# Pre-norm stage rescheduled: sum of squares moved from the vector engine to Pool, first half-tile split pulled into the preceding down projection

A Trainium2 kernel in raw Bass, reviewed for correctness before it was run.

## The reference

~~~python
import numpy as np
import jax, jax.numpy as jnp
from jax import lax
D_MODEL = 1024
BATCH = 1
SEQ = 512
DEPTH = 2
CHUNK = 64
HEAD_DIM = 64
ATTN_HEADS = 8
ATTN_KV_HEADS = 2
ATTN_GROUP = ATTN_HEADS // ATTN_KV_HEADS
WINDOW = 128
WINDOW_CHUNKS = WINDOW // CHUNK
HGRN_HEADS = 8
HGRN_K = 64
HGRN_V = 64
ATTN_WIDTH = ATTN_HEADS * HEAD_DIM
ATTN_KV_WIDTH = ATTN_KV_HEADS * HEAD_DIM
HGRN_KW = HGRN_HEADS * HGRN_K
HGRN_WIDTH = HGRN_HEADS * HGRN_V
MIX_WIDTH = ATTN_WIDTH + HGRN_WIDTH
IN_COLS = ATTN_WIDTH + 2 * ATTN_KV_WIDTH + 2 * HGRN_KW + 2 * HGRN_WIDTH
D_FF = 2816
REL_BUCKETS = 32
REL_MAX_DIST = 128
NORM_EPS = 1e-6
NEG_INF = -1e30
kernel_name = 'hymba_swa_sink_hgrn2_macaron_sandwich'
def rms_norm(x, gain):
    xf = x.astype(jnp.float32)
    y = xf * lax.rsqrt(jnp.mean(xf * xf, axis=-1, keepdims=True) + NORM_EPS)
    return (y * gain.astype(jnp.float32)).astype(x.dtype)
def swiglu(h, w_up, w_down):
    gate, up = jnp.split(h @ w_up, 2, axis=-1)
    return (jax.nn.silu(gate) * up) @ w_down
def t5_bucket(rel):
    nb = REL_BUCKETS // 2
    ret = (rel > 0).astype(np.int32) * nb
    n = np.abs(rel)
    max_exact = nb // 2
    large = max_exact + (np.log(np.maximum(n, 1) / max_exact) / np.log(REL_MAX_DIST / max_exact) * (nb - max_exact)).astype(np.int32)
    large = np.minimum(large, nb - 1)
    return ret + np.where(n < max_exact, n, large)
def sliding_window_sink_attention(q, k, v, sinks, rel_bias):
    b, s = q.shape[0], q.shape[1]
    nc = s // CHUNK
    qb = q.reshape(b, nc, CHUNK, ATTN_KV_HEADS, ATTN_GROUP, HEAD_DIM)
    def band(t):
        t = t.reshape(b, nc, CHUNK, ATTN_KV_HEADS, HEAD_DIM)
        tp = jnp.pad(t, ((0, 0), (WINDOW_CHUNKS - 1, 0), (0, 0), (0, 0), (0, 0)))
        return jnp.concatenate([tp[:, i:i + nc] for i in range(WINDOW_CHUNKS)], axis=2)
    kw, vw = band(k), band(v)
    logits = jnp.einsum('bnqhgd,bnkhd->bnhgqk', qb, kw).astype(jnp.float32) * (HEAD_DIM ** -0.5)
    q_pos = np.arange(CHUNK)[:, None] + (WINDOW_CHUNKS - 1) * CHUNK
    k_pos = np.arange(WINDOW_CHUNKS * CHUNK)[None, :]
    bucket = t5_bucket(k_pos - q_pos)
    bias = jnp.transpose(rel_bias[bucket], (2, 0, 1)).reshape(ATTN_KV_HEADS, ATTN_GROUP, CHUNK, WINDOW_CHUNKS * CHUNK)
    key_chunk = np.arange(nc)[:, None] - (WINDOW_CHUNKS - 1) + k_pos // CHUNK
    valid = key_chunk >= 0
    logits = jnp.where(valid[None, :, None, None, None, :], logits + bias.astype(jnp.float32), NEG_INF)
    sink = sinks.astype(jnp.float32).reshape(ATTN_KV_HEADS, ATTN_GROUP)[None, None, :, :, None, None]
    m = jnp.maximum(jnp.max(logits, axis=-1, keepdims=True), sink)
    p = jnp.exp(logits - m)
    probs = p / (jnp.sum(p, axis=-1, keepdims=True) + jnp.exp(sink - m))
    o = jnp.einsum('bnhgqk,bnkhd->bnqhgd', probs.astype(vw.dtype), vw)
    return o.reshape(b, s, ATTN_WIDTH)
def hgrn2_mixer(q, f, i, gate, lb, norm_gain, first_layer):
    b, s = q.shape[0], q.shape[1]
    nc = s // CHUNK
    qf = jax.nn.silu(q.astype(jnp.float32))
    ff = f.astype(jnp.float32)
    if first_layer:
        log_f = jax.nn.log_sigmoid(ff)
        kf = jax.nn.sigmoid(-ff)
    else:
        lbh = lb.astype(jnp.float32).reshape(HGRN_HEADS, HGRN_K)
        fg = lbh + (1.0 - lbh) * jax.nn.sigmoid(ff)
        log_f = jnp.log(fg)
        kf = 1.0 - fg
    def to_chunks(t, d):
        return t.reshape(b, nc, CHUNK, HGRN_HEADS, d).transpose(1, 0, 3, 2, 4)
    qc, kc, gc = to_chunks(qf, HGRN_K), to_chunks(kf, HGRN_K), to_chunks(log_f, HGRN_K)
    vc = to_chunks(i.astype(jnp.float32), HGRN_V)
    tri = np.tril(np.ones((CHUNK, CHUNK), dtype=bool))[:, :, None]
    def step(state, inp):
        qj, kj, vj, gj = inp
        bcum = jnp.cumsum(gj, axis=2)
        diff = bcum[:, :, :, None, :] - bcum[:, :, None, :, :]
        decay = jnp.where(tri, jnp.exp(jnp.where(tri, diff, 0.0)), 0.0)
        scores = jnp.einsum('bhjk,bhjik,bhik->bhji', qj, decay, kj)
        o = jnp.einsum('bhji,bhiv->bhjv', scores, vj) + jnp.einsum('bhjk,bhkv->bhjv', qj * jnp.exp(bcum), state)
        blast = bcum[:, :, -1:, :]
        new_state = jnp.exp(blast[:, :, 0, :, None]) * state + jnp.einsum('bhik,bhiv->bhkv', kj * jnp.exp(blast - bcum), vj)
        return new_state, o
    s0 = jnp.zeros((b, HGRN_HEADS, HGRN_K, HGRN_V), jnp.float32)
    _, oc = lax.scan(step, s0, (qc, kc, vc, gc))
    o = oc.transpose(1, 0, 3, 2, 4).reshape(b, s, HGRN_HEADS, HGRN_V)
    o = o * lax.rsqrt(jnp.mean(o * o, axis=-1, keepdims=True) + NORM_EPS)
    o = o * norm_gain.astype(jnp.float32).reshape(HGRN_HEADS, HGRN_V)
    o = o.reshape(b, s, HGRN_WIDTH) * jax.nn.silu(gate.astype(jnp.float32))
    return o.astype(gate.dtype)
def setup_inputs(seed: int = 0) -> dict:
    key = jax.random.key(seed)
    ks = jax.random.split(key, 12)
    f32 = jnp.float32
    x = jax.random.normal(ks[0], (BATCH, SEQ, D_MODEL), f32)
    norm_gains = 1.0 + 0.05 * jax.random.normal(ks[1], (DEPTH, 6, D_MODEL), f32)
    w_ffn_in = jax.random.normal(ks[2], (DEPTH, 2, D_MODEL, 2 * D_FF), f32) * D_MODEL ** -0.5
    w_ffn_out = jax.random.normal(ks[3], (DEPTH, 2, D_FF, D_MODEL), f32) * D_FF ** -0.5
    w_in = jax.random.normal(ks[4], (DEPTH, D_MODEL, IN_COLS), f32) * D_MODEL ** -0.5
    w_out = jax.random.normal(ks[5], (DEPTH, MIX_WIDTH, D_MODEL), f32) * MIX_WIDTH ** -0.5
    attn_sinks = 0.5 * jax.random.normal(ks[6], (DEPTH, ATTN_HEADS), f32)
    attn_out_gain = 1.0 + 0.05 * jax.random.normal(ks[7], (DEPTH, ATTN_WIDTH), f32)
    rel_bias = 0.5 * jax.random.normal(ks[8], (REL_BUCKETS, ATTN_HEADS), f32)
    hgrn_lb_logits = 0.5 * jax.random.normal(ks[9], (DEPTH, HGRN_KW), f32)
    hgrn_norm_gain = 1.0 + 0.05 * jax.random.normal(ks[10], (DEPTH, HGRN_WIDTH), f32)
    return {'x': x, 'norm_gains': norm_gains, 'w_ffn_in': w_ffn_in, 'w_ffn_out': w_ffn_out,
            'w_in': w_in, 'w_out': w_out, 'attn_sinks': attn_sinks, 'attn_out_gain': attn_out_gain,
            'rel_bias': rel_bias, 'hgrn_lb_logits': hgrn_lb_logits, 'hgrn_norm_gain': hgrn_norm_gain}
def reference(x, norm_gains, w_ffn_in, w_ffn_out, w_in, w_out, attn_sinks, attn_out_gain,
              rel_bias, hgrn_lb_logits, hgrn_norm_gain):
    b, s = x.shape[0], x.shape[1]
    lb_probs = jax.nn.softmax(hgrn_lb_logits.astype(jnp.float32), axis=0)
    lower_bounds = jnp.cumsum(lb_probs, axis=0) - lb_probs[0]
    splits = [ATTN_WIDTH, ATTN_WIDTH + ATTN_KV_WIDTH, ATTN_WIDTH + 2 * ATTN_KV_WIDTH,
              ATTN_WIDTH + 2 * ATTN_KV_WIDTH + HGRN_KW, ATTN_WIDTH + 2 * ATTN_KV_WIDTH + 2 * HGRN_KW,
              ATTN_WIDTH + 2 * ATTN_KV_WIDTH + 2 * HGRN_KW + HGRN_WIDTH]
    for layer in range(DEPTH):
        g = norm_gains[layer]
        h = rms_norm(x, g[0])
        x = x + 0.5 * rms_norm(swiglu(h, w_ffn_in[layer, 0], w_ffn_out[layer, 0]), g[1])
        h = rms_norm(x, g[2])
        proj = h @ w_in[layer]
        qa, ka, va, qh, fh, ih, gh = jnp.split(proj, splits, axis=-1)
        ya = sliding_window_sink_attention(
            qa.reshape(b, s, ATTN_HEADS, HEAD_DIM), ka.reshape(b, s, ATTN_KV_HEADS, HEAD_DIM),
            va.reshape(b, s, ATTN_KV_HEADS, HEAD_DIM), attn_sinks[layer], rel_bias)
        ya = rms_norm(ya, attn_out_gain[layer])
        yh = hgrn2_mixer(qh.reshape(b, s, HGRN_HEADS, HGRN_K), fh.reshape(b, s, HGRN_HEADS, HGRN_K),
                         ih.reshape(b, s, HGRN_HEADS, HGRN_V), gh, lower_bounds[layer],
                         hgrn_norm_gain[layer], layer == 0)
        y = jnp.concatenate([ya.astype(x.dtype), yh.astype(x.dtype)], axis=-1) @ w_out[layer]
        x = x + rms_norm(y, g[3])
        h = rms_norm(x, g[4])
        x = x + 0.5 * rms_norm(swiglu(h, w_ffn_in[layer, 1], w_ffn_out[layer, 1]), g[5])
    return x
_drawn_inputs = setup_inputs
def setup_inputs(seed=0):
    import zlib
    import numpy as np
    out = dict(_drawn_inputs(seed))
    spreads = {}
    factors = {'attn_sinks': 8.0}
    for name, (base, spread) in spreads.items():
        noise = np.random.default_rng([zlib.crc32(name.encode()), seed]).standard_normal(out[name].shape)
        drawn = base * np.exp(spread * noise) if base else spread * noise
        out[name] = __import__('jax').numpy.asarray(drawn.astype(out[name].dtype))
    for name, factor in factors.items():
        out[name] = (out[name] * factor).astype(out[name].dtype)
    return out
~~~

## The kernel before

This version passed the check below.

Parts that the change does not touch are left out, as marked.

~~~python
from contextlib import ExitStack
import numpy as np
import concourse.bass as bass
from concourse import mybir
from concourse.alu_op_type import AluOpType as ALU
ACT = mybir.ActivationFunctionType
F32 = mybir.dt.float32
F32R = mybir.dt.float32r
U32 = mybir.dt.uint32
AX_X = mybir.AxisListType.X
P = 128
DEPTH, SEQ, D_MODEL, D_FF = 2, 512, 1024, 2816
HEADS, HEAD_DIM, CHUNK = 8, 64, 64
WINDOW = 2 * CHUNK
KT = D_MODEL // P
FT = D_FF // P
NT = HEADS // 2
BUCKETS, REL_MAX_DIST = 32, 128
NORM_EPS = 1e-6
NEG_INF = -1e30
FG_MIN = 2.0 ** -63
HCHUNKS = SEQ // P
HALVES = [64, 32, 16, 8, 4, 2]
NLEV = len(HALVES)
STAGES = NLEV + 3
DD_SLOTS = 4
F, QA, Q, I = range(4)
SCORE_SETS = NLEV // 2 + 1
RELS = WINDOW + CHUNK - 1
RAW_SLOTS, SPLIT_SLOTS, PROJ_BANKS, SQ_SLOTS = 4, 2, 4, 2
TILES = 8
CW = TILES * P
DOWN_CHUNKS = -(-FT // TILES)
FFN_IN, FFN_OUT = 2 * FT, KT * DOWN_CHUNKS
KV_CHUNKS = 4
C_UP0 = 0
C_DOWN0 = C_UP0 + FFN_IN
C_KV = C_DOWN0 + FFN_OUT
C_GROUP0 = C_KV + KV_CHUNKS
C_GROUPS = C_GROUP0 + 4
C_OUT = C_GROUPS + 4 * NT
C_UP1 = C_OUT + KT
C_DOWN1 = C_UP1 + FFN_IN
LAYER_CHUNKS = C_DOWN1 + FFN_OUT
# ... lines 45 to 47 left out
J_KV = J_DOWN0 + KT
J_GROUP0 = J_KV + 2
J_GROUPS = J_GROUP0 + 4
J_OUT = J_GROUPS + 4 * NT
J_UP1 = J_OUT + KT
J_DOWN1 = J_UP1 + FFN_IN
LAYER_JOBS = J_DOWN1 + KT
HALF = SEQ // 2
HALVES_OF = [slice(0, HALF), slice(HALF, SEQ)]
XT = KT + 1
Q_PRE = [0, 16, 36]
Q_YA = 24
Q_POST = [8, 28, 44]
LAYER_SQ = 52
P_GAIN, P_YA, P_YH, P_LB, P_SINK = 0, 6 * KT, 6 * KT + NT, 6 * KT + 2 * NT, 6 * KT + 3 * NT
P_COLS = P_SINK + NT
# ... lines 64 to 80 left out
def build_program(nc, xT, stream, params, sinks, rel_bias, one_hot, masks, out):
    with ExitStack() as ctx:
        def sb(name, shape, dt=F32, scope=ctx):
            return scope.enter_context(nc.sbuf_tensor(name, shape, dt))
        def sem(name):
            return ctx.enter_context(nc.semaphore(name))
        X = sb("X", [P, KT, SEQ])
        HHI = sb("HHI", [P, KT, SEQ], F32R)
        HLO = sb("HLO", [P, KT, SEQ], F32R)
        RAW = sb("RAW", [P, RAW_SLOTS, CW])
        WHI = sb("WHI", [P, SPLIT_SLOTS, CW], F32R)
        WLO = sb("WLO", [P, SPLIT_SLOTS, CW], F32R)
        Y = sb("Y", [P, KT, SEQ])
        R = sb("R", [P, SEQ])
        RP = sb("RP", [P, SEQ])
        SS = sb("SS", [P, SEQ])
        SQ = sb("SQ", [P, SQ_SLOTS, SEQ])
        TMP = sb("TMP", [P, SEQ])
        UB = sb("UB", [P, SEQ])
# ... lines 100 to 114 left out
        with ExitStack() as ffn_scope:
            UHI = sb("UHI", [P, FT, SEQ], F32R, ffn_scope)
            ULO = sb("ULO", [P, FT, SEQ], F32R, ffn_scope)
# ... lines 118 to 120 left out
        KZ = sb("KZ", [P, NLEV, SEQ])
        QC = sb("QC", [P, NLEV, HCHUNKS, P // 2])
        SM = sb("SM", [P, 2, HCHUNKS, P])
        S = sb("S", [P, 8 * WINDOW + 8])
        PT = sb("PT", [P, 8, P])
        PROJ = sb("PROJ", [P, 4, SEQ])
        GATE = sb("GATE", [P, 4, SEQ])
        BC = sb("BC", [P, SEQ])
        KK = sb("KK", [P, SEQ])
        DD = sb("DD", [P, 4, SEQ])
        QB = sb("QB", [P, SEQ])
        KH = sb("KH", [P, SEQ])
        KHT = sb("KHT", [P, HCHUNKS, P])
        VTOK = sb("VTOK", [P, HCHUNKS, P])
        ST = sb("ST", [P, HCHUNKS - 1, HEAD_DIM])
        YR = sb("YR", [P, NT, SEQ])
        YSQ = sb("YSQ", [P, SEQ])
        Slog = S[:, 0:8 * WINDOW].rearrange("p (n k) -> p n k", n=8)
        Ssink = S[:, 8 * WINDOW:]
        SIGF, SIGNF, SIGQ, LF = (GATE[:, n, :] for n in range(4))
        bank = [ctx.enter_context(nc.psum_tensor(f"bank{n}", [P, SEQ], F32)) for n in range(8)]
        rel_scratch = nc.dram_tensor("rel_scratch", (CHUNK * HEADS * RELS,), F32, kind="Internal").ap()
# ... lines 143 to 216 left out
        def _(sp):
# ... lines 218 to 224 left out
            for n in range(RAW_SLOTS):
                sp.dma_start(X[:, 2 * n:2 * n + 2, :], xT[:, 2 * n:2 * n + 2, :]).then_inc(x_dma[n], 16)
                sp.dma_start(RAW[:, n, :], stream[n]).then_inc(w_dma[n], 16)
            sp.dma_start(mask_sb[:], masks).then_inc(mask_dma, 16)
# ... lines 229 to 231 left out
            for half in range(2):
# ... lines 233 to 235 left out
                sp.dma_start(bias[half * 64:half * 64 + 64, :, :], src).then_inc(setup_dma, 16)
            with sp.Fori(1, DEPTH * LAYER_CHUNKS // RAW_SLOTS) as i:
                for n in range(RAW_SLOTS):
                    sp.wait_ge(w_split, i * RAW_SLOTS + (n + 1))
                    sp.dma_start(RAW[:, n, :], stream[i * RAW_SLOTS + n]).then_inc(w_dma[n], 16)
            for k in range(KT):
                sp.wait_ge(x_ready, XT * (3 * DEPTH) + k + 1)
                sp.dma_start(out[:, k, :], X[:, k, :]).then_inc(stored, 16)
            sp.wait_ge(stored, 16 * KT)
        @block.gpsimd
        def _(pool):
            pool.memset(eps[:], NORM_EPS)
            pool.memset(ones[:], 1.0)
            pool.memset(block_ones[:], 0.0)
            pool.memset(ident[:], 0.0)
            pool.drain()
            for h in range(2):
                pool.memset(block_ones[64 * h:64 * h + 64, 64 * h:64 * h + 64], 1.0)
                pool.drain()
            pool.affine_select(out=ident[:], in_=ident[:], compare_op=ALU.not_equal, fill=1.0, base=0,
                               pattern=[[-1, P]], channel_multiplier=1)
            pool.drain()
            pool.memset(small[:, 2, 0:1], 0.0).then_inc(w_split, RAW_SLOTS)
            pool.memset(small[:, 2, 1:2], 0.0).then_inc(w_used, SPLIT_SLOTS)
            pool.memset(small[:, 2, 2:3], 0.0).then_inc(proj_free, PROJ_BANKS - 1)
            pool.memset(small[:, 2, 6:7], 0.0).then_inc(post_r, 2)
            pool.memset(small[:, 2, 3:4], 0.0).then_inc(sq_free, SQ_SLOTS)
            pool.memset(small[:, 2, 5:6], 0.0).then_inc(yh_r, 1)
            pool.memset(small[:, 2, 4:5], 0.0).then_inc(const_ready, 1)
            pool.memset(Y[:, KT // 2:, :], 0.0).then_inc(const_ready, 1)
            def split_lo(L, c, i=0, per=0, cols=CW):
                n = c % RAW_SLOTS
                pool.wait_ge(w_hi, L * LAYER_CHUNKS + i * per + (c + 1))
                pool.tensor_tensor(WLO[:, n % 2, 0:cols], RAW[:, n, 0:cols], WHI[:, n % 2, 0:cols], ALU.subtract)\
                    .then_inc(w_split, 1)
            def exponents(n, it):
                if n >= DD_SLOTS:
                    pool.wait_ge(staged, it * STAGES + (n - DD_SLOTS + 1))
                dst = DD[:, n % DD_SLOTS, :]
                if n == 1:
                    chunked = lambda a: a.rearrange("p (c j) -> p c j", c=HCHUNKS)
                    ins = pool.tensor_tensor(chunked(dst), chunked(BC[:]),
                                             chunked(BC[:])[:, :, P - 1:P].to_broadcast([P, HCHUNKS, P]), ALU.subtract)
                else:
                    m = HALVES[n - 2] if n < STAGES - 1 else 1
                    blocks = BC[:].rearrange("p (b j) -> p b j", j=2 * m)
                    ins = pool.tensor_tensor(dst.rearrange("p (b j) -> p b j", j=2 * m), blocks,
                                             blocks[:, :, m - 1:m].to_broadcast([P, SEQ // (2 * m), 2 * m]), ALU.subtract)
                ins.then_inc(exponent, 1)
            with pool.Fori(0, DEPTH) as L:
                with pool.Fori(0, C_GROUP0 // RAW_SLOTS) as i:
                    for n in range(RAW_SLOTS):
                        split_lo(L, n, i, RAW_SLOTS)
                for c in range(C_GROUP0, C_GROUPS + 2):
                    split_lo(L, c, cols=CW // 2 if c < C_GROUPS else CW)
                with pool.Fori(0, NT) as t:
                    it = L * NT + t
                    split_lo(L, C_GROUPS + 2, t, 4)
                    pool.wait_ge(bc_ready, it + 1)
                    for n in range(1, 6):
                        exponents(n, it)
                    split_lo(L, C_GROUPS + 3, t, 4)
                    for n in range(6, STAGES):
                        exponents(n, it)
                    split_lo(L, C_GROUPS + 4, t, 4)
                    split_lo(L, C_GROUPS + 5, t, 4)
                for c in range(C_OUT + 2, C_OUT + 4):
                    split_lo(L, c)
                with pool.Fori(0, (LAYER_CHUNKS - C_OUT - 4) // RAW_SLOTS) as i:
                    for n in range(RAW_SLOTS):
                        split_lo(L, C_OUT + 4 + n, i, RAW_SLOTS)
        @block.scalar
        def _(act):
            def split_hi(L, c, i=0, per=0, cols=CW):
                n = c % RAW_SLOTS
                assert per % RAW_SLOTS == 0
                act.wait_ge(w_dma[n], (L * (LAYER_CHUNKS // RAW_SLOTS) + i * (per // RAW_SLOTS) + (c // RAW_SLOTS + 1)) * 16)
                act.wait_ge(w_used, L * LAYER_CHUNKS + i * per + (c + 1))
                act.activation(WHI[:, n % 2, 0:cols], RAW[:, n, 0:cols], ACT.Copy).then_inc(w_hi, 1)
            def square(L, q, src):
                act.wait_ge(sq_free, L * LAYER_SQ + (q + 1))
                act.activation(SQ[:, q % 2, :], src, ACT.Square).then_inc(sq_done, 1)
            def rsqrt_mean(dst, src, count):
                act.activation(dst, src, ACT.Ln, scale=1.0 / count, bias=eps[:, 0:1])
                act.drain()
                return act.activation(dst, dst, ACT.Exp, scale=-0.5)
            def pre(L, s, c0, cols=CW):
                gain = cur[:, P_GAIN + 2 * s * KT:]
                if s == 0:
                    act.wait_ge(cur_ready, L + 1)
                for n, w in enumerate(HALVES_OF):
                    act.wait_ge(x_ready, (L * 3 + s) * XT + (n + 1))
                    act.activation(HHI[:, 0, w], X[:, 0, w], ACT.Copy, scale=gain[:, 0:1]).then_inc(h_hi, 1)
                for k in range(1, KT):
                    act.wait_ge(x_ready, (L * 3 + s) * XT + (k + 2))
                    act.activation(HHI[:, k, :], X[:, k, :], ACT.Copy, scale=gain[:, k:k + 1]).then_inc(h_hi, 1)
                    if k > 1:
                        square(L, Q_PRE[s] + k - 2, X[:, k - 2, :])
                    if k in (3, 5):
                        split_hi(L, c0 + (k + 1) // 2)
                for k in (KT - 2, KT - 1):
                    square(L, Q_PRE[s] + k, X[:, k, :])
                split_hi(L, c0 + 4, cols=cols)
                act.wait_ge(pre_sum, L * 3 + (s + 1))
                rsqrt_mean(R[:], bank[4][:], D_MODEL).then_inc(pre_r, 1)
            def down(L, s, c0, j0, per, tail_ahead=True, k_outer=False):
                def body(i, last):
                    for b in range(4):
                        for n in range(per):
                            if k_outer and i == 0:
                                if b == 0:
                                    split_hi(L, c0 + 5)
                            elif not (last and b == 3 and n >= per - (1 if tail_ahead else 2)):
                                split_hi(L, c0 + b * per + n + 2, i, 4 * per)
                        q = Q_POST[s] + b
                        if not (last and b == 3):
                            act.wait_ge(proj_free, L * LAYER_JOBS + i * 4 + (j0 + b + 1 + PROJ_BANKS))
                            act.wait_ge(sq_free, L * LAYER_SQ + i * 4 + (q + 1))
                            act.activation(SQ[:, q % 2, :], Y[:, i * 4 + b, :], ACT.Square).then_inc(sq_done, 1)
                body(0, False)
                body(1, True)
                q = Q_POST[s] + KT - 1
                first, second = HALVES_OF
                act.wait_ge(half_full, L * 3 + (s + 1))
                act.wait_ge(sq_free, L * LAYER_SQ + (q + 1))
                act.activation(SQ[:, q % 2, first], bank[5][:, 0:HALF], ACT.Square).then_inc(half_sq, 1)
                act.wait_ge(half_sum, L * 3 + (s + 1))
                rsqrt_mean(RP[:, first], bank[4][:, 0:HALF], D_MODEL).then_inc(post_r, 1)
                act.wait_ge(w_used, L * LAYER_CHUNKS + (c0 + KT * per + SPLIT_SLOTS))
                act.activation(SQ[:, q % 2, second], bank[6][:, 0:HALF], ACT.Square).then_inc(sq_done, 1)
                act.wait_ge(sq_free, L * LAYER_SQ + (q + 1 + SQ_SLOTS))
                rsqrt_mean(RP[:, second], bank[7][:, 0:HALF], D_MODEL).then_inc(post_r, 1)
                if tail_ahead:
                    split_hi(L, c0 + KT * per + 1)
            def ffn(L, s):
                c0, j0, c1, j1 = ((C_UP0, J_UP0, C_DOWN0, J_DOWN0), None, (C_UP1, J_UP1, C_DOWN1, J_DOWN1))[s]
                f = s // 2
                act.preload_act_table_set("natural_log_exp_and_others")
                pre(L, s, c0)
                act.preload_act_table_set("silu_and_others")
                def body(i, first):
                    for b in range(2):
                        n = (L * 2 + f) * FT + i * 2 + (b + 1)
                        if not first:
                            split_hi(L, c0 + 2 * b + 2, i, 4)
                            split_hi(L, c0 + 2 * b + 3, i, 4)
                        elif b == 0:
                            split_hi(L, c0 + 5)
                        act.wait_ge(proj_free, L * LAYER_JOBS + i * 4 + (j0 + 2 * b + 1 + PROJ_BANKS))
                        act.activation(TMP[:], TMP[:], ACT.Silu).then_inc(silu_ready, 1)
                        act.wait_ge(u_ready, n)
                        if first and b == 0:
                            act.wait_ge(setup_dma, 48)
                        u = UHI[:, b, :] if first else UHI[:, bass.ds(i * 2 + b, 1), :].rearrange("p a n -> p (a n)")
                        act.activation(u, UB[:], ACT.Copy).then_inc(u_hi, 1)
                body(0, True)
                with act.Fori(1, FT // 2) as i:
                    body(i, False)
                act.preload_act_table_set("natural_log_exp_and_others")
                down(L, s, c1, j1, DOWN_CHUNKS, tail_ahead=(s == 0))
            def mixer(L):
                pre(L, 1, C_KV, CW // 2)
                split_hi(L, C_KV + 5, cols=CW // 2)
                for c in range(C_GROUP0 + 2, C_GROUPS + 2):
                    split_hi(L, c, cols=CW // 2 if c < C_GROUPS else CW)
                for half in range(2):
                    act.wait_ge(vwin_full, L * 2 + (half + 1))
                    act.activation(vwin[:, 4 * half:4 * half + 4, :].rearrange("p a b -> p (a b)"), bank[6 + half][:],
                                   ACT.Copy).then_inc(vwin_ready, 1)
                with act.Fori(0, NT) as t:
                    it = L * NT + t
                    def ahead(n):
                        split_hi(L, C_GROUPS + n + 2, t, 4)
                    def decays(n):
                        dst = DD[:, n % DD_SLOTS, :]
                        if n > 0:
                            act.wait_ge(exponent, it * (STAGES - 1) + n)
                        if n == 0:
                            ins = act.activation(dst, BC[:], ACT.Exp)
                        elif n == 1:
                            ins = act.activation(dst, dst, ACT.Exp, scale=-1.0)
                        elif n == STAGES - 1:
                            act.wait_ge(staged, it * STAGES + (STAGES - 2))
                            act.activation(DD[:, 1, :], dst, ACT.Exp, scale=-1.0)
                            ins = act.activation(DD[:, 2, :], dst, ACT.Exp)
                        else:
                            m = HALVES[n - 2]
                            dst = dst.rearrange("p (b u m) -> p b u m", u=2, m=m)
                            act.activation(dst[:, :, 0, :], dst[:, :, 0, :], ACT.Exp, scale=-1.0)
                            ins = act.activation(dst[:, :, 1, :], dst[:, :, 1, :], ACT.Exp)
                        ins.then_inc(decay, 1)
                    act.preload_act_table_set("sigmoid_and_others")
                    act.wait_ge(proj_free, L * LAYER_JOBS + t * 4 + (J_GROUP0 + 3 + PROJ_BANKS))
                    act.activation(SIGF, PROJ[:, F, :], ACT.Sigmoid)
                    act.activation(SIGNF, PROJ[:, F, :], ACT.Sigmoid, scale=-1.0)
                    act.activation(SIGQ, PROJ[:, Q, :], ACT.Sigmoid).then_inc(sig_ready, 1)
                    act.preload_act_table_set("natural_log_exp_and_others")
# ... lines 433 to 442 left out
                    for half in range(2):
                        act.wait_ge(pt_full, it * 2 + (half + 1))
                        act.activation(PT[:, 4 * half:4 * half + 4, :].rearrange("p a b -> p (a b)"),
                                       bank[6 + half][:], ACT.Copy).then_inc(pt_ready, 1)
                    act.wait_ge(vtok_full, it + 1)
                    act.activation(VTOK[:].rearrange("p a b -> p (a b)"), bank[5][:], ACT.Copy).then_inc(vtok_ready, 1)
                    ahead(1)
                    decays(3)
                    act.wait_ge(pv_full, it + 1)
                    act.wait_ge(sq_free, L * LAYER_SQ + t + (Q_YA + 2))
                    act.activation(SQ[:, 0, :], bank[4][:], ACT.Square).then_inc(sq_done, 1)
                    act.activation(Y[:, bass.ds(t, 1), :].rearrange("p a n -> p (a n)"), bank[4][:], ACT.Copy)\
                        .then_inc(ya_ready, 1)
                    act.wait_ge(kht_full, it + 1)
                    act.activation(KHT[:].rearrange("p a b -> p (a b)"), bank[6][:], ACT.Copy).then_inc(kht_ready, 1)
                    for n in range(4, STAGES):
                        decays(n)
                    ahead(2)
                    act.wait_ge(o_full, it + 1)
                    act.activation(YSQ[:], bank[6][:], ACT.Square).then_inc(yh_sq, 1)
                    act.activation(Y[:, bass.ds(t + NT, 1), :].rearrange("p a n -> p (a n)"), bank[6][:], ACT.Copy)
                    ahead(3)
                    act.wait_ge(yh_sum, it + 1)
                    rsqrt_mean(YR[:, bass.ds(t, 1), :].rearrange("p a n -> p (a n)"), bank[7][:], HEAD_DIM).then_inc(yh_r, 1)
                def z_high(k):
                    act.wait_ge(z_ready, L * KT + (k + 1))
                    act.activation(HHI[:, k, :], Y[:, k, :], ACT.Copy).then_inc(z_hi, 1)
                act.wait_ge(ya_sum, L + 1)
                rsqrt_mean(RP[:], bank[4][:], ACT_WIDTH).then_inc(ya_r, 1)
                act.preload_act_table_set("sigmoid_and_others")
                for k in range(NT):
                    z_high(k)
                    act.wait_ge(proj_free, L * LAYER_JOBS + (J_OUT + PROJ_BANKS))
                    act.activation(GATE[:, k, :], PROJ[:, k, :], ACT.Sigmoid).then_inc(g_sig, 1)
                    if k == NT - 1:
                        split_hi(L, C_OUT + 2)
                for k in range(NT, KT):
                    z_high(k)
                    if k == 5:
                        split_hi(L, C_OUT + 3)
                split_hi(L, C_OUT + 4)
                act.preload_act_table_set("natural_log_exp_and_others")
                down(L, 1, C_OUT, J_OUT, 1, k_outer=True)
            act.preload_act_table_set("natural_log_exp_and_others")
            act.wait_ge(setup, 2)
            act.activation(lbw[:, 2:4, :], lbw[:, 0:2, :], ACT.Exp).then_inc(setup_act, 1)
            with act.Fori(0, DEPTH) as L:
                split_hi(L, 0)
                split_hi(L, 1)
                ffn(L, 0)
                mixer(L)
                ffn(L, 2)
        @block.tensor
        def _(pe):
            def chunk(L, c, tiles, hi, lo, b, i=0, per=0, h_sem=None, h_value=None,
                      ready=True, done=True, signal=w_used, w=None, rhs_w=None):
                slot = c % 2
                assert per % 2 == 0
                if ready:
                    pe.wait_ge(w_split, L * LAYER_CHUNKS + i * per + (c + 1 + RAW_SLOTS))
                dst = bank[b][:] if w is None else bank[b][:, w]
                for at, k, first, last in tiles:
                    if h_sem is not None:
                        pe.wait_ge(h_sem, h_value + (k + 1))
                    lhs = slice(at * P, at * P + P)
                    rhs_hi, rhs_lo = (a[:, k, :] if rhs_w is None else a[:, k, rhs_w] for a in (hi, lo))
                    pe.matmul(dst, WHI[:, slot, lhs], rhs_hi, start=first, stop=False)
                    pe.matmul(dst, WHI[:, slot, lhs], rhs_lo, start=False, stop=False)
                    ins = pe.matmul(dst, WLO[:, slot, lhs], rhs_hi, start=False, stop=last)
                if done:
                    ins.then_inc(signal, 1)
            def bank_free(L, j, i=0, per=0, back=PROJ_BANKS):
                pe.wait_ge(proj_free, L * LAYER_JOBS + i * per + (j + 1 + PROJ_BANKS - back))
            FULL = [(k, k, k == 0, k == KT - 1) for k in range(KT)]
            def four(L, c0, h_sem, h_value, halves=False, between=None):
                for k in range(KT):
                    for n in range(2 if halves and k == 0 else 1):
                        w = HALVES_OF[n] if halves and k == 0 else None
                        for j in range(4):
                            if j == 0:
                                pe.wait_ge(h_sem, h_value + k + n + (2 if halves and k > 0 else 1))
                                if (k, n) == (0, 0):
                                    pe.sem_inc(held)
                            chunk(L, c0 + k // 2, [(k % 2 * 4 + j, k, k == 0 and n == 0, k == KT - 1)], HHI, HLO, j,
                                  ready=k % 2 == 0 and j == 0 and n == 0, done=k % 2 == 1 and j == 3, w=w, rhs_w=w)
                            if between is not None:
                                between(k, j)
            def total(src, b, squares, done, lhs=None):
                pe.wait_ge(*squares)
                pe.matmul(bank[b][:], (lhs or ones)[:], src, start=True, stop=True).then_inc(done, 1)
            def pre_total(L, s):
                def at(k, j):
                    if (k, j) == (KT - 1, 0):
                        total(SS[:], 4, (sq_free, L * LAYER_SQ + (Q_PRE[s] + KT + SQ_SLOTS)), pre_sum)
                return at
            def down(L, s, c0, j0, width, hi, lo, h=None, k_outer=False):
                per = -(-width // TILES)
                for m in range(KT):
                    b = m % 4
# ... lines 542 to 547 left out
                    for n in range(per):
# ... lines 549 to 561 left out
                        if last_chunk:
                            pe.wait_ge(sq_free, L * LAYER_SQ + (Q_POST[s] + KT - 1 + SQ_SLOTS))
                            pe.matmul(bank[4][:, own], ones[:], SS[:, first], start=True, stop=False)
                            pe.matmul(bank[7][:, own], ones[:], SS[:, second], start=True, stop=False)
# ... lines 566 to 568 left out
                            chunk(L, c, tiles[cut:], hi, lo, 6, ready=False, w=own, rhs_w=second)
                pe.wait_ge(sq_done, L * LAYER_SQ + (Q_POST[s] + KT))
                pe.matmul(bank[7][:, 0:HALF], ones[:], SQ[:, (Q_POST[s] + KT - 1) % 2, HALVES_OF[1]], start=False, stop=True)\
                    .then_inc(sq_free, 1)
            def ffn(L, s):
                c0, j0, c1, j1 = ((C_UP0, J_UP0, C_DOWN0, J_DOWN0), None, (C_UP1, J_UP1, C_DOWN1, J_DOWN1))[s]
# ... lines 575 to 581 left out
            def mixer(L):
# ... lines 583 to 595 left out
                with pe.Fori(0, NT) as t:
# ... lines 597 to 682 left out
                    for h in range(2):
                        rows = slice(64 * h, 64 * h + 64)
                        for c in range(HCHUNKS):
                            dst = bank[6][rows, c * P:c * P + P]
                            ins = pe.matmul(dst, VTOK[:, c, rows], SM[:, h, c, :], start=True, stop=(c == 0))
                            if c > 0:
                                ins = pe.matmul(dst, ST[rows, c - 1, :], QB[rows, c * P:c * P + P],
                                                start=False, stop=True)
                    ins.then_inc(o_full, 1)
                    next_group(3, 6, 8)
                    total(YSQ[:], 7, (yh_sq, it + 1), yh_sum, block_ones)
                total(RP[:], 4, (sq_free, L * LAYER_SQ + (Q_YA + NT + SQ_SLOTS)), ya_sum)
                down(L, 1, C_OUT, J_OUT, KT, HHI, HLO, (z_lo, L * 8), k_outer=True)
            pe.wait_ge(const_ready, 1)
            pe.wait_ge(setup, 1)
            for n in range(4):
                w = slice(2 * n * RELS, 2 * (n + 1) * RELS)
                ins = pe.matmul(bank[n][0:CHUNK, 0:2 * RELS], ones[0:BUCKETS, 0:CHUNK], oh_rel[:, w], start=True, stop=True)
            ins.then_inc(setup_pe, 1)
            with pe.Fori(0, DEPTH) as L:
                ffn(L, 0)
                mixer(L)
                ffn(L, 2)
        @block.vector
        def _(dve):
            def take(L, c, dst, src, i=0, per=0, jobs_r=True):
                dve.wait_ge(w_used, L * LAYER_CHUNKS + i * per + (c + 1 + SPLIT_SLOTS))
                if jobs_r:
                    return dve.tensor_tensor(dst, src, R[:], ALU.mult)
                return dve.tensor_copy(dst, src)
            def add_square(L, q, n):
                dve.drain()
                dve.wait_ge(sq_done, L * LAYER_SQ + (q + n + 1))
                sq = SQ[:, (q + n) % 2, :]
                if n == 0:
                    dve.tensor_copy(SS[:], sq).then_inc(sq_free, 1)
                else:
                    dve.tensor_tensor(SS[:], SS[:], sq, ALU.add).then_inc(sq_free, 1)
            def low(L, s, k, part=0):
                gain = cur[:, P_GAIN + 2 * s * KT:]
                w = HALVES_OF[part] if k == 0 else slice(0, SEQ)
                dve.wait_ge(h_hi, (L * 3 + s) * XT + k + (part + 1 if k == 0 else 2))
                dve.scalar_tensor_tensor(out=HLO[:, k, w], in0=X[:, k, w], scalar=gain[:, k:k + 1],
                                         in1=HHI[:, k, w], op0=ALU.mult, op1=ALU.subtract).then_inc(h_lo, 1)
            def scaled(s, k, w=slice(0, SEQ)):
                gain = cur[:, P_GAIN + (2 * s - 1) * KT:] if s > 0 else out_gain[:]
                dve.scalar_tensor_tensor(out=Y[:, k, w], in0=Y[:, k, w], scalar=gain[:, k:k + 1],
                                         in1=RP[:, w], op0=ALU.mult, op1=ALU.mult)
            def residual(k, w=slice(0, SEQ)):
                dve.tensor_tensor(X[:, k, w], X[:, k, w], Y[:, k, w], ALU.add).then_inc(x_ready, 1)
            def take_last():
                dve.tensor_copy(Y[:, KT - 1, HALVES_OF[1]], bank[6][:, 0:HALF]).then_inc(proj_free, 1)
            def pre(L, s):
                for n, w in enumerate(HALVES_OF):
                    dve.wait_ge(post_r, (L * 3 + s) * 2 + (n + 1))
                    scaled(s, 0, w)
                    if n == 1:
                        low(L, s, 0, 0)
                    elif s == 0:
                        dve.wait_ge(x_dma[0], 16)
                    dve.drain()
                    residual(0, w)
                for k in range(1, KT):
                    scaled(s, k)
                    low(L, s, k - 1, 1)
                    if k > 2:
                        add_square(L, Q_PRE[s], k - 3)
                    else:
                        dve.drain()
                    if s == 0 and k % 2 == 0:
                        dve.wait_ge(x_dma[k // 2], 16)
                    residual(k)
                    if k == 3:
                        take_last()
                low(L, s, KT - 1)
                for k in range(KT - 3, KT):
                    add_square(L, Q_PRE[s], k)
                dve.wait_ge(pre_r, L * 3 + (s + 1))
            def down(L, s, c0, j0, per, k_outer=False):
                for m in range(KT - 1):
                    c = c0 + 3 if k_outer and m < 4 else c0 + m * per + per - 1
                    take(L, c, Y[:, m, :], bank[m % 4][:], jobs_r=False).then_inc(proj_free, 1)
                    add_square(L, Q_POST[s], m)
                dve.wait_ge(half_sq, L * 3 + (s + 1))
                dve.tensor_copy(Y[:, KT - 1, HALVES_OF[0]], bank[5][:, 0:HALF])
            def ffn(L, s):
                c0, j0, c1, j1 = ((C_UP0, J_UP0, C_DOWN0, J_DOWN0), None, (C_UP1, J_UP1, C_DOWN1, J_DOWN1))[s]
                pre(L, s)
                def body(i, first):
                    for b in range(2):
                        n = (L * 2 + s // 2) * FT + i * 2 + (b + 1)
                        if not (first and b == 0):
                            dve.drain()
                        take(L, c0 + (3 if first else 2 * b), TMP[:], bank[2 * b][:], i, 4).then_inc(proj_free, 1)
                        take(L, c0 + (3 if first else 2 * b + 1), UB[:], bank[2 * b + 1][:], i, 4).then_inc(proj_free, 1)
                        dve.drain()
                        dve.wait_ge(silu_ready, n)
                        dve.tensor_tensor(UB[:], UB[:], TMP[:], ALU.mult).then_inc(u_ready, 1)
                        dve.wait_ge(u_hi, n)
                        hi, lo = ((a[:, b, :] if first else a[:, bass.ds(i * 2 + b, 1), :].rearrange("p a n -> p (a n)"))
                                  for a in (UHI, ULO))
                        dve.tensor_tensor(lo, UB[:], hi, ALU.subtract).then_inc(u_lo, 1)
                body(0, True)
                with dve.Fori(1, FT // 2) as i:
                    body(i, False)
                down(L, s, c1, j1, DOWN_CHUNKS)
            def mixer(L):
                pre(L, 1)
                for n, buf in enumerate((kT, vT)):
                    take(L, C_KV + 3, buf[:, CHUNK:], bank[2 + n][:]).then_inc(proj_free, 1)
                dve.memset(kT[:, 0:CHUNK], 0.0)
                dve.memset(vT[:, 0:CHUNK], 0.0).then_inc(pad_ready, 1)
# ... lines 795 to 799 left out
                dve.wait_ge(mask_dma, 16)
                with dve.Fori(0, NT) as t:
                    it = L * NT + t
                    sink = cur[:, bass.ds(t + P_SINK, 1)]
                    lower, upper = lb[:, bass.ds(t, 1)], lb[:, bass.ds(t + NT, 1)]
                    for n in range(4):
                        take(L, C_GROUP0 + n, PROJ[:, n, :], bank[n][:], t, 4).then_inc(proj_free, 1)
                    dve.wait_ge(sig_ready, it + 1)
                    dve.tensor_scalar(SIGF, SIGF, upper, lower, ALU.mult, ALU.add)
                    dve.drain()
                    dve.tensor_scalar(SIGF, SIGF, FG_MIN, None, ALU.max).then_inc(fg_ready, 1)
# ... lines 811 to 883 left out
                    for n in range(5):
                        stage(n)
                    dve.wait_ge(sq_done, L * LAYER_SQ + t + (Q_YA + 1))
                    dve.tensor_tensor(RP[:], RP[:], SQ[:, 0, :], ALU.add).then_inc(sq_free, 1)
                    dve.wait_ge(ds_full, it + 1)
                    dve.wait_ge(edec_ready, it + 1)
# ... lines 890 to 905 left out
                def z_low(k):
                    dve.wait_ge(z_hi, L * KT + (k + 1))
                    dve.tensor_tensor(HLO[:, k, :], Y[:, k, :], HHI[:, k, :], ALU.subtract).then_inc(z_lo, 1)
                dve.wait_ge(ya_r, L + 1)
                for k in range(KT):
# ... lines 911 to 977 left out
ACT_WIDTH = HEADS * HEAD_DIM
def weight_stream(w_ffn_in, w_ffn_out, w_in, w_out):
# ... lines 980 to 982 left out
    def chunks(tiles, sizes):
# ... lines 984 to 989 left out
        return out.reshape(n * len(sizes), P, CW)
    def k_outer(tiles):
        return tiles.reshape(4, P, 4, 2, P).transpose(2, 1, 3, 0, 4).reshape(4, P, CW)
    def paired(w, axis):
# ... lines 994 to 1027 left out
def kernel(x, norm_gains, w_ffn_in, w_ffn_out, w_in, w_out, attn_sinks, attn_out_gain,
# ... lines 1029 to 1050 left out
    args = [nc.dram_tensor(n, a.shape, mybir.dt.from_np(a.dtype), kind="ExternalInput").ap() for n, a in arrays.items()]
    out = nc.dram_tensor("yT", (P, KT, SEQ), F32, kind="ExternalOutput").ap()
# ... lines 1053 to 1057 left out
~~~

## The change

The change shortens the vector engine's critical path between one sublayer and the next. Pool now accumulates the eight squared tiles of each pre-norm into `SS`, interleaved with its `split_lo` work on the first four weight chunks. For `s` = 1 and 2, the scalar engine rounds the two halves of `X[:, 0]` into `HHI` during the tail of the previous `down`, and each square moves one step earlier. The vector engine is left with scaling, residual addition and the low-part subtraction.

~~~diff
--- before.py
+++ after.py
@@ -281,12 +281,29 @@
                     blocks = BC[:].rearrange("p (b j) -> p b j", j=2 * m)
                     ins = pool.tensor_tensor(dst.rearrange("p (b j) -> p b j", j=2 * m), blocks,
                                              blocks[:, :, m - 1:m].to_broadcast([P, SEQ // (2 * m), 2 * m]), ALU.subtract)
                 ins.then_inc(exponent, 1)
+            def pre(L, s, c0):
+                split_lo(L, c0)
+                split_lo(L, c0 + 1)
+                for k in range(1, KT):
+                    if k > 1:
+                        pool.drain()
+                    pool.wait_ge(sq_done, L * LAYER_SQ + (Q_PRE[s] + k + 1))
+                    if k == 1:
+                        pool.tensor_tensor(SS[:], SQ[:, 0, :], SQ[:, 1, :], ALU.add).then_inc(sq_free, 2)
+                    else:
+                        pool.tensor_tensor(SS[:], SS[:], SQ[:, k % 2, :], ALU.add).then_inc(sq_free, 1)
+                    if k in (2, 5):
+                        split_lo(L, c0 + (k + 4) // 3)
+            def split_rest(L, c0, c1):
+                with pool.Fori(0, (c1 - c0) // RAW_SLOTS) as i:
+                    for n in range(RAW_SLOTS):
+                        split_lo(L, c0 + n, i, RAW_SLOTS)
             with pool.Fori(0, DEPTH) as L:
-                with pool.Fori(0, C_GROUP0 // RAW_SLOTS) as i:
-                    for n in range(RAW_SLOTS):
-                        split_lo(L, n, i, RAW_SLOTS)
+                pre(L, 0, C_UP0)
+                split_rest(L, C_UP0 + 4, C_KV)
+                pre(L, 1, C_KV)
                 for c in range(C_GROUP0, C_GROUPS + 2):
                     split_lo(L, c, cols=CW // 2 if c < C_GROUPS else CW)
                 with pool.Fori(0, NT) as t:
                     it = L * NT + t
@@ -298,13 +315,12 @@
                     for n in range(6, STAGES):
                         exponents(n, it)
                     split_lo(L, C_GROUPS + 4, t, 4)
                     split_lo(L, C_GROUPS + 5, t, 4)
-                for c in range(C_OUT + 2, C_OUT + 4):
+                for c in range(C_OUT + 2, C_UP1):
                     split_lo(L, c)
-                with pool.Fori(0, (LAYER_CHUNKS - C_OUT - 4) // RAW_SLOTS) as i:
-                    for n in range(RAW_SLOTS):
-                        split_lo(L, C_OUT + 4 + n, i, RAW_SLOTS)
+                pre(L, 2, C_UP1)
+                split_rest(L, C_UP1 + 4, LAYER_CHUNKS)
         @block.scalar
         def _(act):
             def split_hi(L, c, i=0, per=0, cols=CW):
                 n = c % RAW_SLOTS
@@ -318,35 +334,37 @@
             def rsqrt_mean(dst, src, count):
                 act.activation(dst, src, ACT.Ln, scale=1.0 / count, bias=eps[:, 0:1])
                 act.drain()
                 return act.activation(dst, dst, ACT.Exp, scale=-0.5)
+            def first_high(L, s, n):
+                act.wait_ge(x_ready, (L * 3 + s) * XT + (n + 1))
+                act.activation(HHI[:, 0, HALVES_OF[n]], X[:, 0, HALVES_OF[n]], ACT.Copy,
+                               scale=cur[:, P_GAIN + 2 * s * KT:][:, 0:1]).then_inc(h_hi, 1)
             def pre(L, s, c0, cols=CW):
                 gain = cur[:, P_GAIN + 2 * s * KT:]
                 if s == 0:
                     act.wait_ge(cur_ready, L + 1)
-                for n, w in enumerate(HALVES_OF):
-                    act.wait_ge(x_ready, (L * 3 + s) * XT + (n + 1))
-                    act.activation(HHI[:, 0, w], X[:, 0, w], ACT.Copy, scale=gain[:, 0:1]).then_inc(h_hi, 1)
+                    for n in range(2):
+                        first_high(L, s, n)
+                        split_hi(L, c0 + n)
                 for k in range(1, KT):
                     act.wait_ge(x_ready, (L * 3 + s) * XT + (k + 2))
                     act.activation(HHI[:, k, :], X[:, k, :], ACT.Copy, scale=gain[:, k:k + 1]).then_inc(h_hi, 1)
-                    if k > 1:
-                        square(L, Q_PRE[s] + k - 2, X[:, k - 2, :])
+                    square(L, Q_PRE[s] + k - 1, X[:, k - 1, :])
                     if k in (3, 5):
                         split_hi(L, c0 + (k + 1) // 2)
-                for k in (KT - 2, KT - 1):
-                    square(L, Q_PRE[s] + k, X[:, k, :])
+                square(L, Q_PRE[s] + KT - 1, X[:, KT - 1, :])
                 split_hi(L, c0 + 4, cols=cols)
                 act.wait_ge(pre_sum, L * 3 + (s + 1))
                 rsqrt_mean(R[:], bank[4][:], D_MODEL).then_inc(pre_r, 1)
-            def down(L, s, c0, j0, per, tail_ahead=True, k_outer=False):
+            def down(L, s, c0, j0, per, k_outer=False):
                 def body(i, last):
                     for b in range(4):
                         for n in range(per):
                             if k_outer and i == 0:
                                 if b == 0:
                                     split_hi(L, c0 + 5)
-                            elif not (last and b == 3 and n >= per - (1 if tail_ahead else 2)):
+                            elif not (last and b == 3 and n >= per - (1 if s < 2 else 2)):
                                 split_hi(L, c0 + b * per + n + 2, i, 4 * per)
                         q = Q_POST[s] + b
                         if not (last and b == 3):
                             act.wait_ge(proj_free, L * LAYER_JOBS + i * 4 + (j0 + b + 1 + PROJ_BANKS))
@@ -362,11 +380,14 @@
                 act.wait_ge(half_sum, L * 3 + (s + 1))
                 rsqrt_mean(RP[:, first], bank[4][:, 0:HALF], D_MODEL).then_inc(post_r, 1)
                 act.wait_ge(w_used, L * LAYER_CHUNKS + (c0 + KT * per + SPLIT_SLOTS))
                 act.activation(SQ[:, q % 2, second], bank[6][:, 0:HALF], ACT.Square).then_inc(sq_done, 1)
+                if s < 2:
+                    first_high(L, s + 1, 0)
                 act.wait_ge(sq_free, L * LAYER_SQ + (q + 1 + SQ_SLOTS))
                 rsqrt_mean(RP[:, second], bank[7][:, 0:HALF], D_MODEL).then_inc(post_r, 1)
-                if tail_ahead:
+                if s < 2:
+                    first_high(L, s + 1, 1)
                     split_hi(L, c0 + KT * per + 1)
             def ffn(L, s):
                 c0, j0, c1, j1 = ((C_UP0, J_UP0, C_DOWN0, J_DOWN0), None, (C_UP1, J_UP1, C_DOWN1, J_DOWN1))[s]
                 f = s // 2
@@ -391,9 +412,9 @@
                 body(0, True)
                 with act.Fori(1, FT // 2) as i:
                     body(i, False)
                 act.preload_act_table_set("natural_log_exp_and_others")
-                down(L, s, c1, j1, DOWN_CHUNKS, tail_ahead=(s == 0))
+                down(L, s, c1, j1, DOWN_CHUNKS)
             def mixer(L):
                 pre(L, 1, C_KV, CW // 2)
                 split_hi(L, C_KV + 5, cols=CW // 2)
                 for c in range(C_GROUP0 + 2, C_GROUPS + 2):
@@ -486,10 +507,8 @@
             act.preload_act_table_set("natural_log_exp_and_others")
             act.wait_ge(setup, 2)
             act.activation(lbw[:, 2:4, :], lbw[:, 0:2, :], ACT.Exp).then_inc(setup_act, 1)
             with act.Fori(0, DEPTH) as L:
-                split_hi(L, 0)
-                split_hi(L, 1)
                 ffn(L, 0)
                 mixer(L)
                 ffn(L, 2)
         @block.tensor
@@ -735,29 +754,23 @@
             def pre(L, s):
                 for n, w in enumerate(HALVES_OF):
                     dve.wait_ge(post_r, (L * 3 + s) * 2 + (n + 1))
                     scaled(s, 0, w)
-                    if n == 1:
+                    dve.drain()
+                    if s == 0 and n == 0:
+                        dve.wait_ge(x_dma[0], 16)
+                    residual(0, w)
+                    if n == 0:
                         low(L, s, 0, 0)
-                    elif s == 0:
-                        dve.wait_ge(x_dma[0], 16)
-                    dve.drain()
-                    residual(0, w)
                 for k in range(1, KT):
                     scaled(s, k)
                     low(L, s, k - 1, 1)
-                    if k > 2:
-                        add_square(L, Q_PRE[s], k - 3)
-                    else:
-                        dve.drain()
                     if s == 0 and k % 2 == 0:
                         dve.wait_ge(x_dma[k // 2], 16)
                     residual(k)
                     if k == 3:
                         take_last()
                 low(L, s, KT - 1)
-                for k in range(KT - 3, KT):
-                    add_square(L, Q_PRE[s], k)
                 dve.wait_ge(pre_r, L * 3 + (s + 1))
             def down(L, s, c0, j0, per, k_outer=False):
                 for m in range(KT - 1):
                     c = c0 + 3 if k_outer and m < 4 else c0 + m * per + per - 1
~~~

## The check

The check is the build for the chip, then a run in the instruction-level simulator with its race detector on. The run must end, and the outputs must be finite and agree with the reference within bounds. The ways it can end:

A. it passes
B. a data race: two accesses to the same memory (SBUF, PSUM or DRAM) that nothing orders, a PSUM bank conflict among them
C. a semaphore race: a wait that different increments can meet, or an increment or clear that is not ordered with a wait and can change what the wait sees
D. deadlock or hang: instructions wait on each other for ever, whether the build finds the cycle, the simulator stops, or the run times out
E. NaN or inf turns up in an output or on the way
F. wrong values: finite, but they differ from the reference by more than the check allows
G. a read of memory that was never written or still holds another tile's data, or an access out of bounds
H. the build refuses the kernel: no space, an operand or instruction that the hardware rules do not allow, or a check of the builder such as low-precision accumulation
I. the chip stops the program with an error

## The review, before the run

**Chunk coverage on Pool.**
- `C_KV` is 68, `C_GROUP0` 72, `C_OUT` 92, `C_UP1` 100 and `LAYER_CHUNKS` 168.
- `pre(L, 0)` takes chunks 0–3, since `(k + 4) // 3` gives 2 and 3. `split_rest(4, 68)` runs 16 trips of four.
- `pre(L, 1)` takes 68–71. Chunks 94–99 are explicit, `pre(L, 2)` takes 100–103, and `split_rest(104, 168)` takes the rest. Every chunk appears once and in order.
- On ACT, `s < 2` reproduces the old `tail_ahead` values. Chunks 0 and 1 moved into `pre` for `s == 0`.

**`sq_done` / `sq_free`.**
- Pool adds 2 at `k == 1` and 1 at each of k = 2..7, which makes 8 per pre-norm as before.
- `Q_PRE` values 0, 16 and 36 are even, so `SQ[:, 0]` and `SQ[:, 1]` hold squares 0 and 1.
- ACT's square 2 needs `sq_free` of `Q_PRE + 3`, and Pool's first add makes it `Q_PRE + 4`.
- `pre_total` waits for the full count, so increments from Pool, DVE and PE do not mix.

**`SS`.**
- PE's reads in the old `down` precede its final `sq_free`. ACT waits for that before the squares that release Pool.
- Later DVE writes follow `pre_r`, which follows PE's `pre_sum`.
- Pool's own accumulation keeps `pool.drain()` from `k == 2` on.

**`first_high` in `down`.**
- For `s == 1`, PE is still reading `HHI` in the output projection. ACT first waits `w_used` for `c0 + KT * per + SPLIT_SLOTS`, which covers the last chunk.
- DVE's write of `HLO[:, 0]` follows `h_hi`, so it is covered too.
- `h_hi` still rises by 9 per pre-norm.

**Deadlock.**
- ACT publishes the first `post_r`. DVE does residual half 0, ACT runs `first_high(…, 0)`, and DVE's `low(L, s, 0, 0)` is released.
- ACT's next wait is `sq_free` from PE, which needs neither of them.
- Pool's `split_lo(c0 + 2)` needs ACT's split at k = 3, which needs chunk `c0` used. That needs `low(1)` at DVE step 2. No cycle is found.

**DVE `pre`, the least trusted place.**
- Step k issues `scaled(s, k)`, which writes `Y[:, k, :]`, then `low(L, s, k - 1, 1)`, then `residual(k)`, which reads `Y[:, k, :]`.
- Previously a drain stood before `residual`: the one opening `add_square` for k > 2, and `else: dve.drain()` for k = 1, 2. Both are gone.
- The half-tile loop above still has `dve.drain()` between `scaled(s, 0, w)` and `residual(0, w)`.
- The remaining wait does not replace it. At k = 1, `low(0, 1)` waits for `h_hi` base + 2, which ACT raises after `residual(0, second)`.
- At k = 4, `low(3)` waits for base + 5, raised after ACT saw `residual(3)`. Each of those events precedes `scaled(k)`, so none proves that its write landed.
- The `x_dma` wait for `s == 0` concerns only the input load. `scaled` increments no semaphore.
- The read-after-write on `Y[:, k, :]` is therefore ordered only by issue order, for k = 1..7 in every pre-norm.
- The Trainium skill's "VectorE: DVE Perf Modes" says a same-engine read-after-write is unsafe without a semaphore. It also reports that one intervening DVE op removed the stale read on the chip, and `low` is such an op. The values may therefore come out right.
- A detector that asks for an ordering edge has none here. The rest of the kernel drains even when another op intervenes, as before the takes into `TMP` and `UB`.

**Other `Y` hazard.** `take_last` writes `Y[:, 7]` at k = 3 and `scaled(7)` reads it. That pair is ordered: `low(4)` waits for `h_hi` raised after `residual(4)`, which follows `take_last`.

**Numerics.** The order of summation is unchanged. Shapes and dtypes are the same, and all Pool operands are in SBUF.

Chances: A 20, B 70, C 2, D 4, E 1, F 1, G 1, H 1, I 0.

Forecast: B

## The result

The version failed with a data race.

~~~text
RaceCondition: Single-core race (core 0)
READ(Y) without proper synchronization with prior op WRITE(Y) which is DVE instruction #37, but this READ is only synchronized with DVE instructions through #36.
Prior Instruction I-4865 : DVE TensorScalarPtr out=[dt.float32@Y_set+512:[[4096, 128], [1, 512]]] in=[dt.float32@Y_set+512:[[4096, 128], [1, 512]], dt.float32@out_gain_set+1:[[8, 128], [1, 1]], dt.float32@RP_set:[[512, 128], [1, 512]]] op0=AluOpType.mult reverse0=False op1=AluOpType.mult reverse1=False apply_transpose=False is_tensor_scalar_addr=False is_scalar_tensor_tensor=True is_tensor_tensor_scan=False negate_second_output=False 
Current Instruction I-4870 : DVE TensorTensor out=[dt.float32@X_set+512:[[4096, 128], [1, 512]]] in=[dt.float32@X_set+512:[[4096, 128], [1, 512]], dt.float32@Y_set+512:[[4096, 128], [1, 512]]] op=AluOpType.add  update:S[x_ready]++1
~~~

## The repair

A later version passed the same check. Against the failing version:

~~~diff
--- before.py
+++ after.py
@@ -757,18 +757,19 @@
                     scaled(s, 0, w)
                     dve.drain()
                     if s == 0 and n == 0:
                         dve.wait_ge(x_dma[0], 16)
                     residual(0, w)
                     if n == 0:
                         low(L, s, 0, 0)
                 for k in range(1, KT):
                     scaled(s, k)
+                    dve.drain()
                     low(L, s, k - 1, 1)
                     if s == 0 and k % 2 == 0:
                         dve.wait_ge(x_dma[k // 2], 16)
                     residual(k)
                     if k == 3:
                         take_last()
                 low(L, s, KT - 1)
                 dve.wait_ge(pre_r, L * 3 + (s + 1))
             def down(L, s, c0, j0, per, k_outer=False):
~~~

## Why

**The pair.** The tool names two DVE instructions.

- I-4865 writes `Y_set+512` in place and takes `out_gain_set+1` and `RP_set`. `Y` and `X` hold `KT * SEQ = 4096` elements per partition, and each `k` covers 512, so offset 512 is `k = 1`. `scaled` uses `out_gain[:]` only for `s == 0`. This is `scaled(0, 1)`.
- I-4870 adds `Y_set+512` into `X_set+512` and raises `x_ready`. It is `residual(1)`.

**The cause.** The old loop ran `scaled(s, k)`, then `low(L, s, k - 1, 1)`, then a drain, then `residual(k)`. For k = 1 and 2 the drain was `else: dve.drain()`. For k > 2 it was the first line of `add_square`, `dve.drain()`. The change moved the sum of squares to Pool and deleted the whole branch. The squares did have to leave the vector engine, but the drain also protected `Y[:, k, :]`, and nothing replaced it.

**Why #36 and not #37.** At k = 1 the DVE code runs in this order:

1. `residual(0, w)` for the second half, which raises `x_ready` to base + 2.
2. `scaled(0, 1)`, which increments nothing. The tool numbers it #37.
3. `low(L, 0, 0, 1)`, which waits for `h_hi` at base + 2.
4. `residual(1)`, which reads `Y[:, 1, :]`.

ACT's `first_high(L, 0, 1)` raises `h_hi` to base + 2 after it has waited for `x_ready` at base + 2. So the wait in step 3 proves that step 1 finished. It proves nothing about step 2, which was issued later. Step 1 stands directly before `scaled(0, 1)` in the code, which fits the tool's "only synchronized with DVE instructions through #36". That #36 is exactly `residual(0, w)` is an inference, since the tool does not print that instruction.

The same argument holds at each later k. `low(k - 1)` waits for an event that follows `residual(k - 1)`, and that comes before `scaled(k)`. The `x_dma` wait for `s == 0` and even k concerns only the load of `X`.

**The repair.** One line is added, `dve.drain()` directly after `scaled(s, k)`. The drain waits until the vector pipeline is empty, so the write of `Y[:, k, :]` has finished before `low` or `residual(k)` starts. It covers k = 1..7 and all three sublayers. It orders the two accesses and does not merely quiet the report.

The old drain stood after `low` and the new one before it. For this pair either place serves, because both stand between the write in `scaled(s, k)` and the read in `residual(k)`.

The repair leaves the rest of the change alone: Pool's `pre`, `split_rest`, `first_high` in the tail of `down`, the earlier squares, and the reordered half-tile loop. The later version passed with all of them, so none of them by itself causes this failure.

**Not settled.** The message names one pair, and the run stopped there. That the pairs at k = 2..7 and in the other sublayers would be reported too follows from the code but was not run. The message does not give the trip of `L`. The run also does not show whether the values would have been wrong.

## On a chip

It may do no harm, but nothing shown guarantees that: the Trainium skill's page "VectorE: DVE Perf Modes" says the pipeline flush that follows each vector instruction by itself (not an explicit drain instruction) does not make a same-engine read-after-write safe, and that a semaphore or one intervening DVE op removed the stale reads it measured. Here `low(L, s, k - 1, 1)` stands between the write and the read, so the values would probably be right. No chip run of this kernel is shown.

## The review in hindsight

The review named the loop, the deleted drains and the unordered buffer, and forecast the right letter. The deciding step was to ask of each surviving wait which write it proves: "Each of those events precedes `scaled(k)`, so none proves that its write landed." That is the reasoning behind the tool's #36 and #37.

It also weighed the intervening `low` correctly. It allowed that the values may come out right on the chip and still kept B for a detector that needs an ordering edge.

One supporting argument was weaker than it looked. "The rest of the kernel drains even when another op intervenes, as before the takes into `TMP` and `UB`" points at a drain that stands before writes to buffers which earlier instructions read, so it guards the opposite hazard. The closer precedent was in the removed lines: the old loop drained with `low` already standing between `scaled(s, k)` and `residual(k)`. That was a read-after-write on the same bytes, in the version that passed.

## What to carry to other kernels

When work moves from one engine to another, look for drains and waits inside the removed calls, and list every pair of accesses they ordered, not only the pair the helper was written for. For each pair left behind, take the waits that remain and ask which instruction's completion each one proves. A wait on an event caused by an instruction before the write says nothing about the write, even when the wait stands between write and read. Issue order on one engine did not satisfy the race detector here, even with another instruction in between.
